# A change to a kernel

A Trainium2 kernel in Tile for eight cores. Each change is traced through the code before it is run; then its result is given, and at the end why.

## The inputs

From the reference program:

~~~python
D_MODEL = 2048
BATCH = 1
SEQ = 256
DEPTH = 1
CHUNK = 64
Q_BLOCK = 128
N_MEM = 256
EPS = 1e-6
ROPE_THETA = 500000.0
FOX_HEADS = 8
FOX_DIM = 128
FOX_W = FOX_HEADS * FOX_DIM
DIFF_HEADS = 4
DIFF_QK_DIM = 64
DIFF_V_DIM = 2 * DIFF_QK_DIM
DIFF_QK_W = DIFF_HEADS * 2 * DIFF_QK_DIM
DIFF_V_W = DIFF_HEADS * DIFF_V_DIM
ROPE_DIM = DIFF_QK_DIM // 4
MEM_HEADS = 4
MEM_DIM = 128
MEM_W = MEM_HEADS * MEM_DIM
D_FF = 5632
IN_SIZES = (FOX_W, FOX_W, FOX_W, FOX_HEADS, DIFF_QK_W, DIFF_QK_W, DIFF_V_W, MEM_W)
D_IN = sum(IN_SIZES)
kernel_name = 'hybrid_gated_fox_diffattn_macaron_block'
_drawn_inputs = setup_float32
def setup_float32(seed: int = 0) -> dict:
    key = jax.random.key(0)
    ks = iter(jax.random.split(key, 48))
    L = DEPTH
    def nrm(shape, fan_in):
        return jax.random.normal(next(ks), shape, jnp.float32) * fan_in ** -0.5
    def gain(n):
        return 1.0 + 0.05 * jax.random.normal(next(ks), (L, n), jnp.float32)
    return {
        'x': jax.random.normal(next(ks), (BATCH, SEQ, D_MODEL), jnp.float32),
        'mem': jax.random.normal(next(ks), (BATCH, N_MEM, D_MODEL), jnp.float32),
        'ffn1_pre_g': gain(D_MODEL),
        'ffn1_w_gate': nrm((L, D_MODEL, D_FF), D_MODEL),
        'ffn1_w_up': nrm((L, D_MODEL, D_FF), D_MODEL),
        'ffn1_w_down': nrm((L, D_FF, D_MODEL), D_FF),
        'ffn1_post_g': gain(D_MODEL),
        'mix_pre_g': gain(D_MODEL),
        'w_in': nrm((L, D_MODEL, D_IN), D_MODEL),
        'fox_f_bias': jax.random.uniform(next(ks), (L, FOX_HEADS), jnp.float32, 1.0, 4.0),
        'diff_lambda_q1': 0.1 * jax.random.normal(next(ks), (L, DIFF_QK_DIM), jnp.float32),
        'diff_lambda_k1': 0.1 * jax.random.normal(next(ks), (L, DIFF_QK_DIM), jnp.float32),
        'diff_lambda_q2': 0.1 * jax.random.normal(next(ks), (L, DIFF_QK_DIM), jnp.float32),
        'diff_lambda_k2': 0.1 * jax.random.normal(next(ks), (L, DIFF_QK_DIM), jnp.float32),
        'diff_head_g': gain(DIFF_V_DIM),
        'mem_norm_g': gain(D_MODEL),
        'w_mem_kv': nrm((L, D_MODEL, 2 * MEM_W), D_MODEL),
        'w_branch_fox': nrm((L, FOX_W, D_MODEL), FOX_W),
        'w_branch_diff': nrm((L, DIFF_V_W, D_MODEL), DIFF_V_W),
        'w_branch_mem': nrm((L, MEM_W, D_MODEL), MEM_W),
        'w_merge_gate': nrm((L, D_MODEL, 3 * D_MODEL), D_MODEL),
        'b_merge_gate': 0.02 * jax.random.normal(next(ks), (L, 3 * D_MODEL), jnp.float32),
        'w_out': nrm((L, D_MODEL, D_MODEL), D_MODEL),
        'mix_post_g': gain(D_MODEL),
        'ffn2_pre_g': gain(D_MODEL),
        'ffn2_w_gate': nrm((L, D_MODEL, D_FF), D_MODEL),
        'ffn2_w_up': nrm((L, D_MODEL, D_FF), D_MODEL),
        'ffn2_w_down': nrm((L, D_FF, D_MODEL), D_FF),
        'ffn2_post_g': gain(D_MODEL),
    }
def setup_float32(seed=0):
    import zlib
    import numpy as np
    out = dict(_drawn_inputs(seed))
    spreads = {}
    factors = {'diff_lambda_q1': 200.0,
     'mem_norm_g': 8.0,
     'b_merge_gate': 8.0,
     'ffn2_post_g': 3.466,
     'diff_lambda_q2': 64.0,
     'diff_lambda_k2': 64.0,
     'diff_head_g': 8.0,
     'fox_f_bias': 3.739}
    for name, (base, spread) in spreads.items():
        noise = np.random.default_rng([zlib.crc32(name.encode()), seed]).standard_normal(out[name].shape)
        drawn = base * np.exp(spread * noise) if base else spread * noise
        out[name] = __import__('jax').numpy.asarray(drawn.astype(out[name].dtype))
    for name, factor in factors.items():
        out[name] = (out[name] * factor).astype(out[name].dtype)
    return out
def setup_inputs():
    return {k: jnp.asarray(v).astype(jnp.bfloat16) for k, v in setup_float32(0).items()}
~~~

## The kernel

This version passes the check below. Parts that the changes do not touch are left out, as marked.

~~~python
import numpy as np
import ml_dtypes
from concourse import mybir
import concourse.bass as bass
BF = mybir.dt.bfloat16
F32 = mybir.dt.float32
AF = mybir.ActivationFunctionType
ALU = mybir.AluOpType
AX = mybir.AxisListType
CORES = ("core_a", "core_b", "hbm")
GROUPS = [list(range(8))]
EPS = 1e-6
NEG = -1e30
P = 128
J = 16
FL = 704
def input_shard_spec():
    col = (None, None, CORES)
    row = (None, CORES, None)
    return {
        "ffn1_w_gate": col,
        "ffn1_w_up": col,
# ... lines 23 to 32 left out
def _tables():
    bf = ml_dtypes.bfloat16
    p = np.arange(P)
    ident = np.eye(P)
    rot = np.zeros((P, P))
    for blk in (0, 64):
        for d in range(8):
            rot[blk + d + 8, blk + d] = -1.0
            rot[blk + d, blk + d + 8] = 1.0
    ones = np.ones((P, P))
    causal = np.where(p[None, :] <= p[:, None], 0.0, NEG)
    sel = (p[:, None] % 16 == np.arange(16)[None, :]).astype(float)
    upper = np.where(p[:, None] <= p[None, :], 1.0, 0.0)
    same_t = (p[:, None] // 8 == p[None, :] // 8) / 2048.0
    cb = np.concatenate([ident, rot, ones, sel, upper, same_t], axis=1).astype(bf)
    pos = np.arange(256, dtype=np.float32)
    inv = (np.float32(500000.0) ** (-np.arange(0, 16, 2, dtype=np.float32) / np.float32(16))).astype(np.float32)
    ang = (pos[:, None] * inv[None, :]).astype(np.float32)
    cos, sin = np.cos(ang).T, np.sin(ang).T
    scal = np.zeros((8, P, 24), np.float32)
    cs = np.zeros((8, P, 2, 256), np.float32)
    um = np.zeros((8, P, 3, P), np.float32)
    for r in range(8):
        cs[r, :, 0] = 1.0
# ... lines 57 to 64 left out
        else:
# ... lines 66 to 71 left out
            scal[r, :, 2] = 1.0
            scal[r, :, 4] = 0.8
            scal[r, :, 5] = -0.5
            um[r, :, 0] = np.where(p[None, :] // 64 <= p[:, None] // 64, 0.0, NEG)
    return dict(
        cb=cb,
        scal=scal.reshape(8 * P, 24),
        cs=cs.reshape(8 * P, 512),
        um=um.reshape(8 * P, 384).astype(bf),
    )
class Interleaver:
    def __init__(self, free_banks):
        self.t = 0.0
        self.events = {}
        self.tasks = []
        self.free_banks = free_banks
    def add(self, gen, prio):
        self.tasks.append([gen, 0.0, None, prio])
    def fire(self, name, delay=0.0):
        self.events[name] = self.t + delay
    def run(self):
        while self.tasks:
            best = None
            for task in self.tasks:
                gen, ready, cond, prio = task
                if cond is not None:
                    if cond[0] == "ev":
                        if cond[1] not in self.events:
                            continue
                        ready = max(ready, self.events[cond[1]])
                    elif len(self.free_banks) < cond[1]:
                        continue
                key = (0, prio) if ready <= self.t else (1, ready)
                if best is None or key < best[0]:
                    best = (key, ready, task)
            assert best is not None, "no task can run"
            _, ready, task = best
            self.t = max(self.t, ready)
            task[2] = None
            try:
                kind, val = next(task[0]); print("IL", round(self.t), task[0].__name__, task[3], kind, val, len(self.free_banks))
            except StopIteration:
                self.tasks.remove(task)
                continue
            if kind == "pe":
                self.t += val
                task[1] = self.t
            elif kind == "wait":
                task[1] = self.t + val
            elif kind == "until":
                task[1] = val
            elif kind == "prio":
                task[3] = val
            else:
                task[1] = self.t
                task[2] = (kind, val)
def kernel(tc, ins, outs):
    engines = {mybir.EngineType.PE, mybir.EngineType.Activation, mybir.EngineType.DVE, mybir.EngineType.SP}
    with tc.sbuf_pool(name="sb", bufs=1) as pool, tc.psum_pool(name="ps", bufs=1) as pp:
        with tc.sbuf_pool(name="wp", bufs=1) as wp:
            with tc.manual_schedule(engines=engines):
                _body(tc, ins, outs, pool, pp, wp)
def _body(tc, ins, outs, pool, pp, wp):
    nc = tc.nc
    out = outs[0]
    tabs = {k: nc.inline_tensor(v, name=f"tab_{k}") for k, v in _tables().items()}
    sp = nc.sync
    gq = nc.gpsimd
    mm = nc.tensor.matmul
    COL = 0.515
    free_banks = list(range(8))
    il = Interleaver(free_banks)
    held = {}
    def bank(shape, name, dt=F32):
        assert free_banks, "no free PSUM bank for " + name
        i = free_banks.pop(0)
        cnt[0] += 1
        t = pp.tile(shape, dt, name=f"{name}_{cnt[0]}", tag=f"b{i}")
        held[id(t)] = (i, t)
        return t
    def free(t):
        free_banks.append(held.pop(id(t))[0])
    cnt = [0]
    def sb(shape, dt, name, tag=None, bufs=None):
        cnt[0] += 1
        n = f"{name}_{cnt[0]}"
        return pool.tile(shape, dt, name=n, tag=tag or n, bufs=bufs)
    def big(name, tag):
        return sb([P, 4096], BF, name, tag=tag)
    def mid(shape, name):
        return sb(shape, BF, name, tag="mid", bufs=3)
    def wt(shape, dt, name, offset):
        cnt[0] += 1
        return wp.tile(shape, dt, name=f"{name}_{cnt[0]}", offset=offset)
    YB = 8 * 4 * FL * 2
    DB = 2 * YB
    table = [None]
    def need(name):
        if table[0] != name:
            nc.scalar.preload_act_table_set(name)
            table[0] = name
    NLE, SILU = "natural_log_exp_and_others", "silu_and_others"
    def act(dst, src, func, **kw):
        if func in (AF.Exp, AF.Ln):
            need(NLE)
        elif func == AF.Silu:
            need(SILU)
        return nc.scalar.activation(dst, src, func, **kw)
    V = nc.vector
    loads = []
    DEPTH = 4
    def load(dst, src, depth=None):
        d = sp.dma_start(out=dst, in_=src)
        loads.append(d)
        if depth and len(loads) > depth:
            tc.add_manual_dep(
                d.ins,
                loads[-1 - depth].ins.name,
                mybir.DependencyInfo(mybir.DependencyClass.Sync, mybir.DependencyReason.DATA),
                reason="short queue ahead of the exchanges",
            )
        return d
    xt = big("x", "bigA")
    xv = xt[:].rearrange("p (h f) -> p h f", h=2)
    xsrc = ins["x"][0].rearrange("(h p) f -> p h f", h=2)
    def load_x(c):
        load(xv[:, :, c * 512 : c * 512 + 512], xsrc[:, :, c * 512 : c * 512 + 512])
# ... lines 199 to 236 left out
    def load_gu(wg, wu, base, order, tiles, depth=None, before=None):
        gv = ins[wg][0].rearrange("(j p) f -> p j f", p=P)
        uv = ins[wu][0].rearrange("(j p) f -> p j f", p=P)
        for c in order:
            if before:
                before(c)
            t = wt([P, 2, 2 * FL], BF, f"{wg}{c}", base + c * 8 * FL)
            for q in (0, 1) if c == 0 and not depth else (slice(0, 2),):
                load(t[:, q, 0:FL], gv[:, 2 * c : 2 * c + 2, :][:, q, :], depth)
                load(t[:, q, FL:], uv[:, 2 * c : 2 * c + 2, :][:, q, :], depth)
            tiles[c] = t
    def load_down(wn, tiles, depth=None):
        for n in range(4):
            t = wt([P, 6, 512], BF, f"{wn}{n}", DB + n * 6144)
            cols = slice(n * 512, n * 512 + 512)
            load(t[64:128, 0, :], ins[wn][0, 0:64, cols], depth)
            wv = ins[wn][0, 64:704, cols].rearrange("(u p) f -> p u f", p=P)
            for u in (0, 2, 4) if depth else (0,):
                n_u = min(2, 5 - u) if depth else 5
                load(t[:, 1 + u : 1 + u + n_u, :], wv[:, u : u + n_u, :], depth)
            tiles[n] = t
    gu1, wd1 = [None] * 8, [None] * 4
    memh = []
    def before_gu1(c):
        if c in (2, 4, 5):
            load_x({2: 1, 4: 2, 5: 3}[c])
        if c == 5:
            for h in range(2):
                t = wt([P, 2048], BF, "mem", YB + 33024 + h * 4096)
                load(t[:], ins["mem"][0, h * 128 : h * 128 + 128, :])
                memh.append(t[:])
# ... lines 268 to 276 left out
    def load_win(slot, n, off):
        for j in range(0, 16, 4):
            load(win[:, j : j + 4, slot * P : slot * P + n], wiv[:, j : j + 4, bass.ds(off, n)], DEPTH)
# ... lines 280 to 321 left out
    free(wps)
    def rstd_into(dst, src):
        act(dst, src, AF.Ln, bias=epst[:])
        act(dst, dst, AF.Exp, scale=-0.5)
    def transpose_step(src, diags, gain, dst, j2, blk):
        ps = bank([P, 2, 256], "tp")
        for q in range(2):
            for h in range(2):
                mm(ps[:, q, h * 128 : h * 128 + 128], lhsT=blk(src[h], j2 * 2 + q), rhs=diags[h][:, 0:P], start=True, stop=True)
        for q in range(2):
            j = j2 * 2 + q
            if q == 0:
                act(dst[:, j, :], ps[:, q, :], AF.Copy, scale=gain[:, j : j + 1])
            else:
                V.tensor_scalar(dst[:, j, :], ps[:, q, :], gain[:, j : j + 1], None, op0=ALU.mult)
        free(ps)
    def gu_lhs(gu, j, m):
        w = gu[j // 2][:, j % 2, :]
        o = 640 if m == 10 else (m % 2) * 768 + (m // 2) * P
        return w[:, o : o + P]
    h1 = big("h1", "bigB")
    h1v = h1[:].rearrange("p (j t) -> p j t", j=J)
# ... lines 344 to 355 left out
    def x_step(j2):
        transpose_step(xs_, idents, g1T, h1v, j2, lambda s, j: s[:, j * P : j * P + P])
        if j2 % 2 == 1:
            c = j2 // 2
            cols = slice(c * 512, c * 512 + 512)
            act(xjk[:, 0:512], xs_[0][:, cols], AF.Square, accum_out=xss[:, 0, c : c + 1])
            V.scalar_tensor_tensor(xjk[:, 1024:1536], xs_[1][:, cols], 1.0, xs_[1][:, cols], op0=ALU.mult, op1=ALU.mult, accum_out=xss[:, 1, c : c + 1])
    def scale_diag(sums, dg):
        xr = sb([P, 2], F32, "xrs")
        V.tensor_reduce(xr[:], sums[:], axis=AX.X, op=ALU.add)
        V.tensor_scalar(xr[:], xr[:], 1.0 / 2048, None, op0=ALU.mult)
        rstd_into(xr[:], xr[:])
        for h in range(2):
            V.tensor_scalar(dg[:, h, :], ident, xr[:, h : h + 1], None, op0=ALU.mult)
    def scale_bcast(dst, dg):
        yield "banks", 1
        rps = bank([P, 2, P], "rbc")
        for h in range(2):
            mm(rps[:, h, :], lhsT=onesf[:], rhs=dg[:, h, :], start=True, stop=True)
        act(dst, rps[:].rearrange("p h t -> p (h t)"), AF.Copy)
        free(rps)
        yield "pe", 500
    def transpose_gains():
        gps = bank([P, 1024], "gps", BF)
        nc.tensor.transpose(gps[:, 0:71], grow[0:71, :], ident[0:71, 0:71])
        V.tensor_copy(gT[:], gps[:, 0:71])
        free(gps)
        V.scalar_tensor_tensor(ag_s[:], hg, scal[:, 4:5], scal[:, 3:4], op0=ALU.mult, op1=ALU.add)
        V.tensor_copy(fbs[:], fb8[:])
# ... lines 385 to 389 left out
    def gate_up(gu, moving, order, ko, ac, sl):
        yield "banks", 3
        bk = [bank([P, 4, P], "gu2") for _ in range(3)]
        def one(m, i):
            mm(
                bk[m // 4][:, m % 4, :],
                lhsT=gu_lhs(gu, order[i], m),
                rhs=moving(order[i]),
                start=(i == 0 and m % 4 == 0),
                stop=(i == J - 1),
                skip_group_check=True,
            )
        for i in range(ko):
            for m in range(11):
                one(m, i)
            yield "pe", 11 * 128 * COL
        need(SILU)
        for b in (2, 0, 1):
            nm = min(4, 11 - 4 * b)
            for m in range(4 * b, 4 * b + nm):
                for i in range(ko, J):
                    one(m, i)
                    if i % 8 == 7:
                        yield "pe", min(8, J - ko) * 128 * COL
            v = bk[b]
            if b == 2:
                act(sl[64:128, 4, :], v[0:64, 0, :], AF.Silu)
                act(sl[0:64, 5, :], v[64:128, 0, :], AF.Silu)
                act(sl[64:128, 5, :], v[0:64, 2, :], AF.Silu)
                V.tensor_tensor(ac[:, 5, :], sl[:, 5, :], v[:, 1, :], op=ALU.mult)
            else:
                k = 2 * b
                act(sl[64:128, k : k + 2, :], v[0:64, 0:4:2, :], AF.Silu)
                act(sl[0:64, k + 1 : k + 3, :], v[64:128, 0:4:2, :], AF.Silu)
                if b == 0:
                    V.tensor_tensor(ac[64:128, 0, :], sl[64:128, 0, :], bk[2][64:128, 2, :], op=ALU.mult)
                    V.tensor_tensor(ac[:, 1, :], sl[:, 1, :], v[:, 1, :], op=ALU.mult)
                else:
                    V.tensor_tensor(ac[:, 2, :], sl[:, 2, :], bk[0][:, 3, :], op=ALU.mult)
                    V.tensor_tensor(ac[:, 3:5, :], sl[:, 3:5, :], v[:, 1:4:2, :], op=ALU.mult)
        for t in bk:
            free(t)
    gbanks = [bank([P, 2, 256], "gu") for _ in range(6)]
    KO = 12
# ... lines 434 to 437 left out
    def gu_mm(j, m, start, stop):
        mm(gbanks[m // 2][:, m % 2, :], lhsT=gu_lhs(gu1, j, m), rhs=h1v[:, j, :], start=start, stop=stop, skip_group_check=True)
    def done(gen):
        for _ in gen:
            pass
# ... lines 443 to 466 left out
    for k in (5, 0, 1, 2, 3, 4):
        nm = 1 if k == 5 else 2
        for m in range(2 * k, 2 * k + nm):
            for j in range(KO, J):
                gu_mm(j, m, False, j == J - 1)
        gu = sb([P, 2, 256], BF, "gus", tag="xg" if k == 5 else ("t1", "t2", "gexp")[k % 3], bufs=1)
        V.tensor_tensor(gu[:, 0:nm, :], gbanks[k][:, 0:nm, :], rbc[:].unsqueeze(1).to_broadcast([P, nm, 256]), op=ALU.mult)
        free(gbanks[k])
# ... lines 475 to 495 left out
    def evac(ps, dst, n):
        o = n * 512
        if n == 3:
            act(dst[:, o : o + 256], ps[:, 0:256], AF.Copy)
            V.tensor_copy(dst[:, o + 256 : o + 512], ps[:, 256:512])
        elif n % 2 == 1:
            act(dst[:, o : o + 512], ps[:], AF.Copy)
        else:
            V.tensor_copy(dst[:, o : o + 512], ps[:])
        free(ps)
    def down(actv, wd, h, arrive=None):
        part = sb([P, 2048], BF, "part", tag="xch", bufs=4)
        recv = sb([P, 2048], BF, "recv", tag="xch", bufs=4)
        for n in range(4):
            if arrive:
                yield "until", arrive(n)
            yield "banks", 1
            ps = bank([P, 512], "dn")
            for k in range(6):
                p0 = 64 if k == 0 else 0
                mm(ps[:], lhsT=actv[p0:, k, :], rhs=wd[n][p0:, k, :], start=(k == 0), stop=(k == 5))
                if k == 2:
                    yield "pe", 3 * 512 * COL
            evac(ps, part, n)
            if n == 3:
                all_to_all(part, recv, h)
            yield "pe", 3 * 512 * COL
        return recv
    def all_to_all(part, recv, h):
        with tc.collective(replica_groups=GROUPS, shared_outs=[recv[:]], sems=1, stream=f"a2a{h}") as cc:
            (r,) = cc.sems
            inc = 0
            for i in range(2):
                cols = slice(i * 1024, i * 1024 + 1024)
                inc += cc.remote_dma_broadcast_einops(
                    recv[:, cols], part[:, cols], remote_sem=r, rearrange="R (S p) f -> S (R p) f", sizes=dict(S=8, p=16)
                )
            cc.wait_inc(r, inc, acquire=[recv[:]])
    def all_gather(dst, src, stream):
        with tc.collective(replica_groups=GROUPS, shared_outs=[dst], sems=1, stream=stream) as cc:
            (r,) = cc.sems
            inc = cc.remote_dma_broadcast_einops(dst, src, remote_sem=r, repeat="R p f -> S p R f")
            cc.wait_inc(r, inc, acquire=[dst])
    A2A_NS, AG_NS = 4800, 4000
    def square_sum(src, name):
        sq = sb([P, 256], BF, name, tag="sq", bufs=2)
        act(sq[:], src, AF.Square)
        yield "wait", 600
        yield "banks", 1
        ps = bank([P, 512], "ms")
        for j in range(J):
            mm(ps[:, 0:16], lhsT=mean2048[:], rhs=sq[:, j * 16 : j * 16 + 16], start=(j == 0), stop=(j == J - 1))
        r = sb([P, 16], F32, "rstd", tag="rstd", bufs=4)
        rstd_into(r[:], ps[:, 0:16])
        free(ps)
        yield "pe", 250
        return r
    def bc_j(r):
        return r[:].unsqueeze(1).to_broadcast([P, 16, 16])
    def bc_t(g):
        return g.unsqueeze(2).to_broadcast([P, 16, 16])
    def jt(ap):
        return ap.rearrange("p (j t) -> p j t", j=16)
    def post_norm(recv, xres, gpost, gpre, factor, name):
        yield "banks", 2
        ps = bank([P, 512], "rs")
        for j in range(J):
            mm(ps[:, j * 16 : j * 16 + 16], lhsT=recv[:, j * P : j * P + P], rhs=sel, start=True, stop=True)
        yield "pe", 250
        y = ps[:, 0:256]
        yg = sb([P, 256], F32, "yg", tag="yg", bufs=1)
        V.scalar_tensor_tensor(jt(yg[:]), jt(y), factor, bc_t(gpost), op0=ALU.mult, op1=ALU.mult)
        r = yield from square_sum(y, "sqa")
        free(ps)
        xn = sb([P, 256], F32, name, tag=name, bufs=1)
        V.tensor_tensor(jt(yg[:]), jt(yg[:]), bc_j(r), op=ALU.mult)
        V.tensor_tensor(xn[:], yg[:], xres, op=ALU.add)
        yield "wait", 1300
        xg = sb([P, 256], F32, "xg", tag="xg", bufs=1)
        V.tensor_tensor(jt(xg[:]), jt(xn[:]), bc_t(gpre), op=ALU.mult)
        r2 = yield from square_sum(xn[:], "sqb")
        hb = sb([P, 256], BF, "hb", tag="hb", bufs=2)
        V.tensor_tensor(jt(hb[:]), jt(xg[:]), bc_j(r2), op=ALU.mult)
        return xn, hb
    hmix = big("hmix", "bigB")
    hmv = hmix[:].rearrange("p (h r j t) -> p h r j t", h=2, r=8, j=16)
    kmem = sb([P, 256], BF, "kmemb")
    vmem = sb([P, 2, P], BF, "vmemb")
    a_s, b_s = scal[:, 2:3], scal[:, 3:4]
    lsc = sb([P, 4], F32, "lsc")
    def memory():
        mT = big("mT", "bigA")
        mTv = mT[:].rearrange("p (j t) -> p j t", j=J)
        for j2 in range(8):
            yield "banks", 1
            ps = bank([P, 2, 256], "tp")
            for q in range(2):
                for h in range(2):
                    blk = memh[h].rearrange("t (p j) -> t j p", j=J)[:, 2 * j2 + q, :]
                    mm(ps[:, q, h * P : h * P + P], lhsT=blk, rhs=ident, start=True, stop=True)
            if j2 % 2 == 0:
                act(mTv[:, 2 * j2 : 2 * j2 + 2, :], ps[:], AF.Copy)
            else:
                V.tensor_copy(mTv[:, 2 * j2 : 2 * j2 + 2, :], ps[:])
            free(ps)
            yield "pe", 4 * 128 * COL
            yield "wait", 200
        yield from scale_bcast(rmem[:], mdg)
        yield "wait", 500
        yield "banks", 1
        kps = bank([P, 512], "kmem")
        for j in range(J):
            mm(kps[:, 0:256], lhsT=wkv[:, j, :], rhs=mTv[:, j, :], start=(j == 0), stop=(j == J - 1))
            if j % 4 == 3:
                yield "pe", 4 * 256 * COL
        mine = sb([P, 256], BF, "kvmine", tag="hb", bufs=2)
        V.tensor_tensor(mine[:], kps[:, 0:256], rmem[:], op=ALU.mult)
        free(kps)
        every = mid([P, 8, 256], "kvall")
        all_gather(every[:], mine[:], "m")
        lw = sb([1, 2, 64], F32, "lw")
        V.tensor_tensor(lw[:], lamv[:, 0:4:2, :], lamv[:, 1:4:2, :], op=ALU.mult)
        ls = sb([1, 2], F32, "ls")
        V.tensor_reduce(ls[:], lw[:], axis=AX.X, op=ALU.add)
        act(ls[:], ls[:], AF.Exp)
        lam1 = sb([1, 1], F32, "lam1")
        V.scalar_tensor_tensor(lam1[:], ls[:, 0:1], 0.2, ls[:, 1:2], op0=ALU.add, op1=ALU.subtract)
        yield "wait", 1500
        yield "banks", 1
        lps = bank([P, 512], "lam")
        mm(lps[:, 0:1], lhsT=onesf[0:1, :], rhs=lam1[:], start=True, stop=True)
        lam = sb([P, 1], F32, "lam")
        V.tensor_scalar(lam[:], lps[:, 0:1], a_s, None, op0=ALU.mult)
        free(lps)
        V.scalar_tensor_tensor(lsc[:, 3:4], lam[:], -1.0, lam[:], op0=ALU.mult, op1=ALU.max)
        V.tensor_scalar(lsc[:, 3:4], lsc[:, 3:4], 1.0, None, op0=ALU.max)
        V.reciprocal(lsc[:, 0:1], lsc[:, 3:4])
        V.scalar_tensor_tensor(lsc[:, 1:2], lam[:], -1.0, lsc[:, 0:1], op0=ALU.mult, op1=ALU.mult)
        V.scalar_tensor_tensor(lsc[:, 2:3], lsc[:, 0:1], EPS, lsc[:, 0:1], op0=ALU.mult, op1=ALU.mult)
        yield "wait", AG_NS
        yield "prio", URGENT
        vpid = V.partition_id()
        head = V.snap(vpid % 4)
        V.tensor_scalar(kmem[:], every[:, bass.ds(head, 1), :].rearrange("p o k -> p (o k)"), a_s, None, op0=ALU.mult)
        vt = sb([P, 256], BF, "vt", tag="vt")
        V.tensor_scalar(vt[:], every[:, bass.ds(head + 4, 1), :].rearrange("p o k -> p (o k)"), a_s, None, op0=ALU.mult)
        yield "wait", 500
        yield "banks", 1
        vps = bank([P, 8, P], "vt", BF)
        for h in range(2):
            nc.tensor.transpose(vps[:, h, :], vt[:, h * P : h * P + P], ident)
        V.tensor_copy(vmem[:], vps[:, 0:2, :])
        free(vps)
        il.fire("mem")
    k0 = sb([P, 256], BF, "k0")
    k1 = sb([P, 256], BF, "k1")
    v0 = sb([P, 2, P], BF, "v0")
    v1 = sb([P, 2, P], BF, "v1")
    lfb = [None, None]
    FS = 128.0**-0.5
    def project(h):
        if h == 1:
            yield "ev", "mem"
        hv = hmv[:, h]
        hc = mid([P, J, P], "hc")
# ... lines 661 to 666 left out
        def qk(ps, m, slot):
            for j in range(J):
                mm(ps[:, m, :], lhsT=win[:, j, slot * P : slot * P + P], rhs=hv[:, :, j, :], start=(j == 0), stop=(j == J - 1))
                if j % 8 == 7:
                    yield "pe", 8 * 128 * COL
        yield from qk(ps0, 0, 0)
        yield from qk(ps0, 1, 2)
# ... lines 674 to 680 left out
        for j in range(J):
            mm(vps[:, 0:264], lhsT=hc[:, j, :], rhs=win[:, j, 4 * P : 6 * P + 8], start=(j == 0), stop=(j == J - 1))
            if j % 4 == 3:
                yield "pe", 4 * 264 * COL
        mm(rps[:, 0:256], lhsT=rotm, rhs=raw[:].rearrange("p a t -> p (a t)"), start=True, stop=True)
        yield "pe", 256 * COL
        z8 = sb([P, 8], F32, "z8", tag="z8", bufs=2)
        V.tensor_tensor(z8[:], vps[:, 256:264], fbs[:], op=ALU.add)
        z = sb([P, 8], F32, "z", tag="z", bufs=2)
        V.scalar_tensor_tensor(z[:, 0:8], z8[:], -1.0, z8[:], op0=ALU.mult, op1=ALU.max)
        act(z[:, 0:8], z[:, 0:8], AF.Exp, scale=-1.0)
        act(z[:, 0:8], z[:, 0:8], AF.Ln, bias=1.0)
# ... lines 693 to 705 left out
        lf = sb([P, 2, P], F32, f"lf{h}")
        for sl in range(2):
            V.tensor_scalar(lf[:, sl, :], onesf[:], zr[:, sl : sl + 1], None, op0=ALU.mult)
        lfb[h] = lf
        yield from qk(ps1, 0, 1)
        yield from qk(ps1, 1, 3)
        q1 = sb([P, P], BF, "q1", tag="q1", bufs=2)
        act(q1[:], ps1[:, 0, :], AF.Copy, scale=FS)
        free(ps0)
        yield "ev", "mem"
        V.scalar_tensor_tensor(k1[:, h * P : h * P + P], ps1[:, 1, :], b_s, kmem[:, h * P : h * P + P], op0=ALU.mult, op1=ALU.add)
        V.scalar_tensor_tensor(v1[:, h, :], vps[:, 128:256], b_s, vmem[:, h, :], op0=ALU.mult, op1=ALU.add)
        free(ps1)
        free(vps)
        if h == 1:
            il.fire("projected")
        yield "wait", 1000
        return q1, qu
    def softmax(ps, nk, nm):
        mx = sb([P, 1], F32, "mx", tag="mx" + nm, bufs=2)
        V.tensor_reduce(mx[:], ps, axis=AX.X, op=ALU.max, negate=True)
        pr = sb([P, 256], BF, "pr", tag="pr" + nm, bufs=2)
        rs = sb([P, 2], F32, "rs", tag="rs" + nm, bufs=2)
        act(pr[:, 0:nk], ps, AF.Exp, bias=mx[:], accum_out=rs[:, 0:1])
        return pr, rs
    def diag(rs, scalar, nm):
        V.reciprocal(rs[:, 1:2], rs[:, 0:1])
        dg = sb([P, P], BF, "dga", tag="dga" + nm, bufs=2)
        if scalar is None:
            V.tensor_scalar(dg[:], ident, rs[:, 1:2], None, op0=ALU.mult)
        else:
            V.tensor_scalar(dg[:], ident, rs[:, 1:2], scalar, op0=ALU.mult, op1=ALU.mult)
        return dg
    def attend(h, q1, qu):
        y = sb([P, 2, P], BF, "y", tag="ymine", bufs=2)
        nk = P * (h + 1)
        kw = dict(skip_group_check=True)
        def forget(ps, slot):
            if h == 1:
                mm(ps[:, 0:P], lhsT=lfb[0][:, slot, :], rhs=upper, start=False, stop=False, **kw)
                mm(ps[:, P:256], lhsT=lfb[0][:, slot, :], rhs=onesf[:], start=False, stop=False, **kw)
            mm(ps[:, nk - P : nk], lhsT=lfb[h][:, slot, :], rhs=upper, start=False, stop=True, **kw)
        yield "banks", 2
        ups = bank([P, 2, 256], "ul")
        for m in range(2):
            mm(ups[:, m, 0:nk], lhsT=qu[:, m, :], rhs=k0[:, 0:nk], start=(m == 0), stop=False, **kw)
            mm(ups[:, m, nk - P : nk], lhsT=ident, rhs=umt[:, 0, :], start=False, stop=(m == 1), **kw)
        forget(ups[:, 0, :], 0)
        fps = bank([P, 512], "fl")
        if h == 0:
            mm(fps[:, 0:P], lhsT=q1[:], rhs=k1[:, 0:P], start=True, stop=False, **kw)
            mm(fps[:, P:256], lhsT=q1[:], rhs=kmem[:, P:256], start=False, stop=False, **kw)
            mm(fps[:, 0:256], lhsT=ident, rhs=umt[:, 1:3, :].rearrange("p a t -> p (a t)"), start=False, stop=False, **kw)
        else:
            mm(fps[:, 0:256], lhsT=q1[:], rhs=k1[:], start=True, stop=False, **kw)
            mm(fps[:, P:256], lhsT=ident, rhs=umt[:, 1, :], start=False, stop=False, **kw)
        forget(fps, 1)
        yield "pe", 1024 * COL + 900
        u0, r0 = softmax(ups[:, 0, 0:nk], nk, "u0")
        u1, r1 = softmax(ups[:, 1, 0:nk], nk, "u1")
        fp, rf = softmax(fps[:, 0:256], 256, "f")
        d0 = diag(r0, lsc[:, 0:1], "u0")
        d1 = diag(r1, lsc[:, 1:2], "u1")
        df = diag(rf, None, "f")
        free(ups)
        free(fps)
        yield "wait", 2400
        yield "banks", 2
        pt = bank([P, 2, P], "pt")
        for b in range(h + 1):
            mm(pt[:, b, :], lhsT=u0[:, b * P : b * P + P], rhs=d0[:], start=True, stop=False)
            mm(pt[:, b, :], lhsT=u1[:, b * P : b * P + P], rhs=d1[:], start=False, stop=True)
        pu = sb([P, 2, P], BF, "pu", tag="pu", bufs=2)
        V.tensor_copy(pu[:, 0 : h + 1, :], pt[:, 0 : h + 1, :])
        free(pt)
        ptf = bank([P, 2, P], "ptf")
        for b in range(2):
            mm(ptf[:, b, :], lhsT=fp[:, b * P : b * P + P], rhs=df[:], start=True, stop=True)
        pf = sb([P, 2, P], BF, "pf", tag="pf", bufs=2)
        act(pf[:], ptf[:], AF.Copy)
        free(ptf)
        yield "pe", 6 * 128 * COL
        yield "wait", 600
        yield "banks", 2
        yps = bank([P, P], "y")
        for b in range(h + 1):
            mm(yps[:], lhsT=v0[:, b, :], rhs=pu[:, b, :], start=(b == 0), stop=(b == h))
        yfps = bank([P, P], "yf")
        for b in range(2):
            vv = vmem[:, 1, :] if (h == 0 and b == 1) else v1[:, b, :]
            mm(yfps[:], lhsT=vv, rhs=pf[:, b, :], start=(b == 0), stop=(b == 1))
        yield "pe", 4 * 128 * COL
        sq = sb([P, P], BF, "squ", tag="squ", bufs=2)
        act(sq[:], yps[:], AF.Square)
        V.tensor_copy(y[:, 1, :], yfps[:])
        free(yfps)
        yield "prio", URGENT - 1
        yield "wait", 400
        yield "banks", 1
        msp = bank([P, 512], "msu")
        mm(msp[:, 0:P], lhsT=mean128[:], rhs=sq[:], start=True, stop=True)
        rr = sb([P, P], F32, "rr", tag="rr", bufs=1)
        act(rr[:], msp[:, 0:P], AF.Ln, bias=lsc[:, 2:3])
        act(rr[:], rr[:], AF.Exp, scale=scal[:, 5:6])
        free(msp)
        V.scalar_tensor_tensor(y[:, 0, :], yps[:], ag_s[:], rr[:], op0=ALU.mult, op1=ALU.mult)
        free(yps)
        yall = mid([P, 8, 256], "yall")
        all_gather(yall[:], y[:].rearrange("p a t -> p (a t)"), f"ag{h}")
        yield "prio", URGENT + h
        yield "wait", 1500 + AG_NS
        return yall
    gate_out = [[None, None], [None, None]]
    def gates(h):
        hv = hmv[:, h]
        yield "ev", f"hmix{h}"
        for m in range(2):
            yield "banks", 2
            ps = bank([P, 3, P], "gt")
            for i in range(3):
                for j in range(J):
                    mm(ps[:, i, :], lhsT=wgate[i][:, j, m * P : m * P + P], rhs=hv[:, :, j, :], start=(j == 0), stop=(j == J - 1))
                    if j % 8 == 7:
                        yield "pe", 8 * 128 * COL
            e = sb([P, 3, P], F32, "gexp", tag="gexp", bufs=1)
            for i in range(3):
                V.tensor_scalar(e[:, i, :], ps[:, i, :], bmT[:, 2 * i + m : 2 * i + m + 1], -43.0, op0=ALU.add, op1=ALU.max)
            free(ps)
            act(e[:], e[:], AF.Exp, scale=-1.0)
            act(e[:], e[:], AF.Ln, bias=1.0)
            g = sb([P, 3, P], BF, "gate", tag="gate", bufs=4)
            act(g[:], e[:], AF.Exp, scale=-1.0)
            gate_out[h][m] = g
            il.fire(f"gates{h}{m}")
    def merge(h, yall):
        mg = sb([P, 2, P], BF, "mg", tag="mg", bufs=2)
        br = []
        for m in range(2):
            yield "banks", 2
            ps = bank([P, 3, P], "br")
            for i, (f, n) in enumerate([(0, 8), (8, 4), (12, 4)]):
                for k in range(n):
                    r, sl = (k // 2, k % 2) if i == 0 else (4 + k, i - 1)
                    mm(ps[:, i, :], lhsT=wbr[:, f + k, m * P : m * P + P], rhs=yall[:, r, sl * P : sl * P + P], start=(k == 0), stop=(k == n - 1))
                yield "pe", n * 128 * COL
            br.append(ps)
        for m in range(2):
            yield "ev", f"gates{h}{m}"
            pr = sb([P, 3, P], F32, "mprod", tag="gexp", bufs=1)
            V.tensor_tensor(pr[:], br[m][:], gate_out[h][m][:], op=ALU.mult)
            free(br[m])
            V.tensor_tensor(pr[:, 0, :], pr[:, 0, :], pr[:, 1, :], op=ALU.add)
            V.tensor_tensor(mg[:, m, :], pr[:, 0, :], pr[:, 2, :], op=ALU.add)
        yield "wait", 1500
        if h == 1:
            yield "ev", "sent1"
        part = sb([P, 2048], BF, "pmix", tag="xch", bufs=4)
        recv = sb([P, 2048], BF, "rmix", tag="xch", bufs=4)
        for n in range(4):
            yield "banks", 1
            ps = bank([P, 512], "wo")
            for m in range(2):
                mm(ps[:], lhsT=mg[:, m, :], rhs=wo[:, m, n * 512 : n * 512 + 512], start=(m == 0), stop=(m == 1))
            evac(ps, part, n)
            if n == 3:
                all_to_all(part, recv, h)
            yield "pe", 1024 * COL
        return recv
    gfin = wt([P, 256], F32, "gfin", 43520)
    URGENT, BULK = 0, 10
    def half(h):
        yield "prio", BULK + h
        yield "wait", 1300
        rc = yield from down(act1[:, :, h * P : h * P + P], wd1, h)
        yield "prio", URGENT + h
        yield "wait", A2A_NS
        x1, hb = yield from post_norm(rc, xT[:, h * 256 : h * 256 + 256], gcol["ffn1_post_g"], gcol["mix_pre_g"], 0.5, f"x1{h}")
        all_gather(hmix[:, h * 2048 : h * 2048 + 2048].rearrange("p (r f) -> p r f", r=8), hb[:], f"ag{h}")
        il.fire(f"hmix{h}", 1000 + AG_NS)
        yield "wait", 1000 + AG_NS
        yield "prio", URGENT + 4 + h
        q = yield from project(h)
        yield "prio", URGENT + h
        yall = yield from attend(h, *q)
        rc = yield from merge(h, yall)
        yield "wait", A2A_NS
        x2, hb = yield from post_norm(rc, x1[:], gcol["mix_post_g"], gcol["ffn2_pre_g"], 1.0, f"x2{h}")
        if h == 0:
            h2s.append(big("h2", "bigA"))
        h2 = h2s[0]
        all_gather(h2[:, h * 2048 : h * 2048 + 2048].rearrange("p (r f) -> p r f", r=8), hb[:], f"ag{h}")
        if h == 0:
            il.fire("sent1")
        xs = sb([P, 2, 16, 8], F32, "xs", tag="xs", bufs=1)
        act(xs[:], x2[:].rearrange("p (c b t) -> p b t c", c=8, b=2), AF.Copy)
        if h == 0:
            V.tensor_scalar(gfin[:], gfin_b[:], 0.5, None, op0=ALU.mult)
            nc.gpsimd.memset(selc[:], 0.0)
            for c in range(8):
                nc.gpsimd.tensor_copy(selc[:, c, :].rearrange("p (t k) -> p t k", k=8)[:, :, c], sel)
        yield "wait", 1000
        yield "banks", 1
        ps = bank([P, 2, P], "xr")
        for b in range(2):
            nc.tensor.transpose(ps[:, b, :], xs[:, b].rearrange("p t c -> p (t c)"), identf)
        xr = sb([P, 256], F32, "xr", tag=f"x1{h}", bufs=1)
        act(xr[:], ps[:].rearrange("p b d -> p (b d)"), AF.Copy)
        free(ps)
        yield "pe", 430
        yield "wait", AG_NS
        yield "prio", BULK + h
        hv = h2[:].rearrange("p (h r j t) -> p h r j t", h=2, r=8, j=16)[:, h]
        order = [2 * c + q for c in range(7, -1, -1) for q in range(2)]
        yield from gate_up(gu2, lambda j: hv[:, :, j, :], order, 12 if h == 0 else 0, act2[:, h], sil[:, h])
        need(NLE)
        yield "wait", 900
        rc = yield from down(act2[:, h], wd2, h)
        yield "prio", URGENT + 2 + h
        yield "wait", A2A_NS
        yield "banks", 2
        ps = bank([P, 512], "fin")
        for c in range(8):
            mm(ps[:, 0:256], lhsT=selc[:, c, :], rhs=rc[:, c * 256 : c * 256 + 256], start=(c == 0), stop=(c == 7))
        yield "pe", 2048 * COL
        jk = sb([P, 256], BF, "jk2", tag="sq", bufs=2)
        ss = sb([P, 1], F32, "ssf", tag="ssf", bufs=2)
        act(jk[:], ps[:, 0:256], AF.Square, accum_out=ss[:])
        yg = sb([P, 256], F32, "ygf", tag="yg", bufs=1)
        V.tensor_tensor(yg[:], ps[:, 0:256], gfin[:], op=ALU.mult)
        free(ps)
        yield "wait", 700
        sps = bank([P, 512], "sst")
        mm(sps[:, 0:1], lhsT=same_t, rhs=ss[:], start=True, stop=True)
        yield "pe", 300
        r = sb([P, 1], F32, "rf", tag="rf", bufs=2)
        rstd_into(r[:], sps[:, 0:1])
        free(sps)
        ob = sb([P, 256], BF, "ob", tag="hb", bufs=2)
        V.scalar_tensor_tensor(ob[:], yg[:], r[:], xr[:], op0=ALU.mult, op1=ALU.add)
        fin = mid([P, 8, 256], "finall")
        all_gather(fin[:], ob[:], f"ag{h}")
        sp.dma_start(
            out=out[0, h * 128 : h * 128 + 128, :].rearrange("(r t) (c d) -> (t c) r d", r=8, c=8),
            in_=fin[:],
        )
    def ffn2_loads():
        yield "ev", "mem"
        load_gu("ffn2_w_gate", "ffn2_w_up", YB, range(7, 5, -1), gu2, 3)
        yield "ev", "projected"
        load_gu("ffn2_w_gate", "ffn2_w_up", YB, range(5, -1, -1), gu2, 3)
        load_down("ffn2_w_down", wd2, DEPTH)
    h2s = []
    act2 = sb([P, 2, 6, P], BF, "act2", tag="acts")
    il.add(ffn2_loads(), -1)
    il.add(half(0), 0)
    il.add(half(1), 1)
    il.add(memory(), BULK + 0.5)
    il.add(gates(0), BULK + 2)
    il.add(gates(1), BULK + 3)
    il.run()
~~~

## The check

Each version is built for the chip and then run in the instruction-level simulator with its race detector on. The run must end, and the outputs must be finite and agree with the reference within bounds. A version can fail by a data race, a semaphore race, a deadlock, NaN or inf, wrong values, a read of memory that it has not written, or a refusal by the build. The simulator fills memory that was never written with NaN and refuses most reads of bytes that still belong to an earlier tile. Tile gives a tile its slot at its first write; tiles of one tag take their slots in the order in which the code first writes them, while other ready work may be reordered; a deadlock over slots is found when the kernel is built.

## Change 1, to the kernel above

~~~diff
--- before.py
+++ after.py
@@ -85,11 +85,19 @@
         self.events = {}
         self.tasks = []
         self.free_banks = free_banks
+        self.clock = {"act": 0.0, "dve": 0.0}
+        self.chain = 0.0
+    def op(self, engine, ns):
+        end = max(self.clock[engine], self.chain) + ns
+        self.clock[engine] = end
+        self.chain = end + 130.0
     def add(self, gen, prio):
         self.tasks.append([gen, 0.0, None, prio])
     def fire(self, name, delay=0.0):
-        self.events[name] = self.t + delay
+        self.events[name] = max(self.t, self.chain) + delay
     def run(self):
+        for e in self.clock:
+            self.clock[e] = 0.0
         while self.tasks:
             best = None
             for task in self.tasks:
@@ -107,6 +115,7 @@
             assert best is not None, "no task can run"
             _, ready, task = best
             self.t = max(self.t, ready)
+            self.chain = self.t + 100.0
             task[2] = None
             try:
                 kind, val = next(task[0]); print("IL", round(self.t), task[0].__name__, task[3], kind, val, len(self.free_banks))
@@ -116,6 +125,8 @@
             if kind == "pe":
                 self.t += val
                 task[1] = self.t
+            elif kind == "sync":
+                task[1] = self.chain + val
             elif kind == "wait":
                 task[1] = self.t + val
             elif kind == "until":
@@ -125,6 +136,20 @@
             else:
                 task[1] = self.t
                 task[2] = (kind, val)
+def _cols(*aps):
+    sizes = [int(np.prod(a.shape[1:])) for a in aps if hasattr(a, "shape")]
+    return max(sizes, default=0)
+class Counted:
+    def __init__(self, engine, il):
+        self.engine, self.il = engine, il
+    def __getattr__(self, name):
+        call = getattr(self.engine, name)
+        def counted(*args, **kw):
+            n = _cols(*args)
+            if n:
+                self.il.op("dve", 70.0 + 1.04 * n)
+            return call(*args, **kw)
+        return counted
 def kernel(tc, ins, outs):
     engines = {mybir.EngineType.PE, mybir.EngineType.Activation, mybir.EngineType.DVE, mybir.EngineType.SP}
     with tc.sbuf_pool(name="sb", bufs=1) as pool, tc.psum_pool(name="ps", bufs=1) as pp:
@@ -169,6 +194,7 @@
     def need(name):
         if table[0] != name:
             nc.scalar.preload_act_table_set(name)
+            il.op("act", 1280.0)
             table[0] = name
     NLE, SILU = "natural_log_exp_and_others", "silu_and_others"
     def act(dst, src, func, **kw):
@@ -176,8 +202,9 @@
             need(NLE)
         elif func == AF.Silu:
             need(SILU)
+        il.op("act", 90.0 + 0.85 * _cols(src))
         return nc.scalar.activation(dst, src, func, **kw)
-    V = nc.vector
+    V = Counted(nc.vector, il)
     loads = []
     DEPTH = 4
     def load(dst, src, depth=None):
@@ -536,11 +563,11 @@
             (r,) = cc.sems
             inc = cc.remote_dma_broadcast_einops(dst, src, remote_sem=r, repeat="R p f -> S p R f")
             cc.wait_inc(r, inc, acquire=[dst])
-    A2A_NS, AG_NS = 4800, 4000
+    A2A_NS, AG_NS = 4000, 4000
     def square_sum(src, name):
         sq = sb([P, 256], BF, name, tag="sq", bufs=2)
         act(sq[:], src, AF.Square)
-        yield "wait", 600
+        yield "sync", 100
         yield "banks", 1
         ps = bank([P, 512], "ms")
         for j in range(J):
@@ -570,7 +597,7 @@
         xn = sb([P, 256], F32, name, tag=name, bufs=1)
         V.tensor_tensor(jt(yg[:]), jt(yg[:]), bc_j(r), op=ALU.mult)
         V.tensor_tensor(xn[:], yg[:], xres, op=ALU.add)
-        yield "wait", 1300
+        yield "sync", 0
         xg = sb([P, 256], F32, "xg", tag="xg", bufs=1)
         V.tensor_tensor(jt(xg[:]), jt(xn[:]), bc_t(gpre), op=ALU.mult)
         r2 = yield from square_sum(xn[:], "sqb")
@@ -599,9 +626,8 @@
                 V.tensor_copy(mTv[:, 2 * j2 : 2 * j2 + 2, :], ps[:])
             free(ps)
             yield "pe", 4 * 128 * COL
-            yield "wait", 200
         yield from scale_bcast(rmem[:], mdg)
-        yield "wait", 500
+        yield "sync", 0
         yield "banks", 1
         kps = bank([P, 512], "kmem")
         for j in range(J):
@@ -620,7 +646,7 @@
         act(ls[:], ls[:], AF.Exp)
         lam1 = sb([1, 1], F32, "lam1")
         V.scalar_tensor_tensor(lam1[:], ls[:, 0:1], 0.2, ls[:, 1:2], op0=ALU.add, op1=ALU.subtract)
-        yield "wait", 1500
+        yield "sync", 100
         yield "banks", 1
         lps = bank([P, 512], "lam")
         mm(lps[:, 0:1], lhsT=onesf[0:1, :], rhs=lam1[:], start=True, stop=True)
@@ -632,14 +658,14 @@
         V.reciprocal(lsc[:, 0:1], lsc[:, 3:4])
         V.scalar_tensor_tensor(lsc[:, 1:2], lam[:], -1.0, lsc[:, 0:1], op0=ALU.mult, op1=ALU.mult)
         V.scalar_tensor_tensor(lsc[:, 2:3], lsc[:, 0:1], EPS, lsc[:, 0:1], op0=ALU.mult, op1=ALU.mult)
-        yield "wait", AG_NS
         yield "prio", URGENT
+        yield "sync", AG_NS - 1000
         vpid = V.partition_id()
         head = V.snap(vpid % 4)
         V.tensor_scalar(kmem[:], every[:, bass.ds(head, 1), :].rearrange("p o k -> p (o k)"), a_s, None, op0=ALU.mult)
         vt = sb([P, 256], BF, "vt", tag="vt")
         V.tensor_scalar(vt[:], every[:, bass.ds(head + 4, 1), :].rearrange("p o k -> p (o k)"), a_s, None, op0=ALU.mult)
-        yield "wait", 500
+        yield "sync", 100
         yield "banks", 1
         vps = bank([P, 8, P], "vt", BF)
         for h in range(2):
@@ -719,7 +745,7 @@
         free(vps)
         if h == 1:
             il.fire("projected")
-        yield "wait", 1000
+        yield "sync", 0
         return q1, qu
     def softmax(ps, nk, nm):
         mx = sb([P, 1], F32, "mx", tag="mx" + nm, bufs=2)
@@ -760,7 +786,8 @@
             mm(fps[:, 0:256], lhsT=q1[:], rhs=k1[:], start=True, stop=False, **kw)
             mm(fps[:, P:256], lhsT=ident, rhs=umt[:, 1, :], start=False, stop=False, **kw)
         forget(fps, 1)
-        yield "pe", 1024 * COL + 900
+        yield "pe", 1024 * COL
+        yield "wait", 100
         u0, r0 = softmax(ups[:, 0, 0:nk], nk, "u0")
         u1, r1 = softmax(ups[:, 1, 0:nk], nk, "u1")
         fp, rf = softmax(fps[:, 0:256], 256, "f")
@@ -769,7 +796,7 @@
         df = diag(rf, None, "f")
         free(ups)
         free(fps)
-        yield "wait", 2400
+        yield "sync", 0
         yield "banks", 2
         pt = bank([P, 2, P], "pt")
         for b in range(h + 1):
@@ -784,8 +811,7 @@
         pf = sb([P, 2, P], BF, "pf", tag="pf", bufs=2)
         act(pf[:], ptf[:], AF.Copy)
         free(ptf)
-        yield "pe", 6 * 128 * COL
-        yield "wait", 600
+        yield "sync", 0
         yield "banks", 2
         yps = bank([P, P], "y")
         for b in range(h + 1):
@@ -800,7 +826,7 @@
         V.tensor_copy(y[:, 1, :], yfps[:])
         free(yfps)
         yield "prio", URGENT - 1
-        yield "wait", 400
+        yield "sync", 0
         yield "banks", 1
         msp = bank([P, 512], "msu")
         mm(msp[:, 0:P], lhsT=mean128[:], rhs=sq[:], start=True, stop=True)
@@ -813,7 +839,7 @@
         yall = mid([P, 8, 256], "yall")
         all_gather(yall[:], y[:].rearrange("p a t -> p (a t)"), f"ag{h}")
         yield "prio", URGENT + h
-        yield "wait", 1500 + AG_NS
+        yield "sync", AG_NS
         return yall
     gate_out = [[None, None], [None, None]]
     def gates(h):
@@ -831,8 +857,11 @@
             for i in range(3):
                 V.tensor_scalar(e[:, i, :], ps[:, i, :], bmT[:, 2 * i + m : 2 * i + m + 1], -43.0, op0=ALU.add, op1=ALU.max)
             free(ps)
+            yield "sync", 0
             act(e[:], e[:], AF.Exp, scale=-1.0)
+            yield "sync", 0
             act(e[:], e[:], AF.Ln, bias=1.0)
+            yield "sync", 0
             g = sb([P, 3, P], BF, "gate", tag="gate", bufs=4)
             act(g[:], e[:], AF.Exp, scale=-1.0)
             gate_out[h][m] = g
@@ -856,9 +885,8 @@
             free(br[m])
             V.tensor_tensor(pr[:, 0, :], pr[:, 0, :], pr[:, 1, :], op=ALU.add)
             V.tensor_tensor(mg[:, m, :], pr[:, 0, :], pr[:, 2, :], op=ALU.add)
-        yield "wait", 1500
-        if h == 1:
-            yield "ev", "sent1"
+            yield "sync", 0
+        yield "sync", 0
         part = sb([P, 2048], BF, "pmix", tag="xch", bufs=4)
         recv = sb([P, 2048], BF, "rmix", tag="xch", bufs=4)
         for n in range(4):
@@ -878,17 +906,17 @@
         yield "wait", 1300
         rc = yield from down(act1[:, :, h * P : h * P + P], wd1, h)
         yield "prio", URGENT + h
-        yield "wait", A2A_NS
+        yield "sync", A2A_NS
         x1, hb = yield from post_norm(rc, xT[:, h * 256 : h * 256 + 256], gcol["ffn1_post_g"], gcol["mix_pre_g"], 0.5, f"x1{h}")
         all_gather(hmix[:, h * 2048 : h * 2048 + 2048].rearrange("p (r f) -> p r f", r=8), hb[:], f"ag{h}")
-        il.fire(f"hmix{h}", 1000 + AG_NS)
-        yield "wait", 1000 + AG_NS
+        il.fire(f"hmix{h}", AG_NS)
+        yield "sync", AG_NS
         yield "prio", URGENT + 4 + h
         q = yield from project(h)
         yield "prio", URGENT + h
         yall = yield from attend(h, *q)
         rc = yield from merge(h, yall)
-        yield "wait", A2A_NS
+        yield "sync", A2A_NS
         x2, hb = yield from post_norm(rc, x1[:], gcol["mix_post_g"], gcol["ffn2_pre_g"], 1.0, f"x2{h}")
         if h == 0:
             h2s.append(big("h2", "bigA"))
@@ -903,7 +931,7 @@
             nc.gpsimd.memset(selc[:], 0.0)
             for c in range(8):
                 nc.gpsimd.tensor_copy(selc[:, c, :].rearrange("p (t k) -> p t k", k=8)[:, :, c], sel)
-        yield "wait", 1000
+        yield "sync", 100
         yield "banks", 1
         ps = bank([P, 2, P], "xr")
         for b in range(2):
@@ -917,11 +945,11 @@
         hv = h2[:].rearrange("p (h r j t) -> p h r j t", h=2, r=8, j=16)[:, h]
         order = [2 * c + q for c in range(7, -1, -1) for q in range(2)]
         yield from gate_up(gu2, lambda j: hv[:, :, j, :], order, 12 if h == 0 else 0, act2[:, h], sil[:, h])
+        yield "sync", 0
         need(NLE)
-        yield "wait", 900
         rc = yield from down(act2[:, h], wd2, h)
         yield "prio", URGENT + 2 + h
-        yield "wait", A2A_NS
+        yield "sync", A2A_NS
         yield "banks", 2
         ps = bank([P, 512], "fin")
         for c in range(8):
@@ -933,7 +961,7 @@
         yg = sb([P, 256], F32, "ygf", tag="yg", bufs=1)
         V.tensor_tensor(yg[:], ps[:, 0:256], gfin[:], op=ALU.mult)
         free(ps)
-        yield "wait", 700
+        yield "sync", 0
         sps = bank([P, 512], "sst")
         mm(sps[:, 0:1], lhsT=same_t, rhs=ss[:], start=True, stop=True)
         yield "pe", 300
~~~

### Trace

1. Hunks, in the diff's order.
 - Interleaver: adds `clock`, `chain`, `op`, the kind "sync" and a new time for `fire`. It runs only in Python, and it decides the program order on PE, ACT, DVE and SP.
 - `Counted` wraps `nc.vector`. `need` and `act` call `il.op`.
 - `A2A_NS` becomes 4000. Many "wait" values become "sync" in square_sum, post_norm, memory, project, attend and half.
 - attend: the 900 leaves the "pe" yield. Two waits around pt/ptf and yps become one "sync". No bank changes.
 - gates: three new `yield "sync", 0` between the writes of `e` (tag "gexp", bufs=1) and the three ACT calls.
 - merge: one sync per `m`. `yield "ev", "sent1"` goes, ahead of part/recv (tag "xch", bufs=4).
 - half: `hmix` fires at chain + 4000. A sync comes before `need(NLE)` after gate_up.

2. Is `Counted` legal Python? `V.partition_id()` has no arguments, so `_cols()` returns 0 and no op is counted. `V.snap(vpid % 4)` passes a register expression. If it has no `shape`, the list is empty. For tiles and APs, `shape[1:]` gives integers, including `every[:, bass.ds(head, 1), :]` with 1 and 256. The call itself is forwarded unchanged, so no instruction is altered.

3. Does `il.op` before `run` leave bad state? `run` resets both clocks, and `self.chain = self.t + 100.0` is set at each resume. Code before `run` that drains generators ignores the kinds. "sync" sets `task[1] = self.chain + val`, a finite number. Closed.

4. Can a shorter estimate cause a race? Tile derives dependencies from tile accesses, and collectives carry `acquire=[...]`, so time estimates order issue but do not replace semaphores. An early issue only stalls a queue. The real danger is program order within a queue combined with slots of one tag.

5. "xch" without `sent1`. First writes in order, in the printed lines: ffn1 h0 part/recv, ffn1 h1, then the merges. Merge h1 would take the slots of ffn1 h1, whose last readers are the `rs` matmuls in post_norm of half 1, issued before that half's project. Those reads precede merge(1) in the same generator. The streams `a2a0` and `a2a1` are distinct. `fire("sent1")` is left with no listener, which is harmless. No cycle is found here.

6. "gexp" in merge. `pr` is written and last read (`mg[:, m, :]`) before the new `yield "sync", 0`, so `pr` is never open over a yield. The slot is freed by DVE work alone.

7. "gexp" in gates. Before the change, `e` was written by DVE and read by Exp, Ln and Exp with no yield, so no other task could write a "gexp" tile between. Now three yields stand while `e` is open. Two gates tasks exist, and both use the single slot. Question: can gates(1) write its `e` and issue an ACT instruction on it before gates(0) issues its last Exp?

8. The consequence, if so. Let e0 belong to gates(0) and e1 to gates(1). DVE's first write of e1 must wait for e0's release, which needs every accessor, including `act(g[:], e[:], AF.Exp, scale=-1.0)` of gates(0). The Trainium skill calls the ScalarE queue strict FIFO, and `manual_schedule` covers Activation. If ACT's order is ..., Exp(e1), ..., g(e0), then Exp(e1) waits for DVE, DVE waits for g(e0), and g(e0) stands behind Exp(e1). That is a cycle.

9. Are both gates live together? gates(0) waits for `hmix0` and gates(1) for `hmix1`. Their priorities are 12 and 13. project runs at 4 or 5, memory at 10.5 and down at 10 or 11, so all outrank them. After hmix0, project(0) has four qk runs of 2 × 527 plus 16 × 264 × 0.515 ≈ 2175, about 6.5 µs of PE at priority 4 in the printed lines. down(1), about 6.3 µs at priority 11, and memory also precede gates(0). So gates(0) gets its PE time late, and hmix1 may well have fired before it ends. Part of project is left out, so the exact instant is not formed.

10. Interleave with both live. Each `m` of a gate is six PE steps of 8 × 128 × 0.515 = 527 ns.
 - gates(0) m=0 writes e0 and yields. Suppose that gates(1) starts on PE and has filled five of its steps when the three syncs have run out.
 - gates(0) m=1 then takes PE for six steps (priority 12 beats 13).
 - At t0 it writes its next e: three DVE ops of 70 + 133 = 203. chain = t0 + 100 + 3 × 333 ≈ t0 + 1099, dve clock ≈ t0 + 969.
 - gates(1) now has one step left: it writes e1 at about t0 + 527. Its first op starts at the dve clock 969 and ends 1172, and its sync is ready near 1172 + 666 + 130 ≈ t0 + 1968.

11. The other side. gates(0)'s first Exp issues at about t0 + 1099: chain = 1099 + 100 + 90 + 326 + 130 = 1745. Ln issues at 1745: chain ≈ 2391. The last Exp issues at 2391. gates(1)'s Exp(e1) is ready at 1968, before 2391. At that moment gates(0) is not ready, so the key `(1, ready)` picks gates(1), whose ready time is the earlier, unless more urgent work advances t. ACT then reads Exp(e0), Ln(e0), Exp(e1), g(e0), which is the cycle of step 8.

12. Does another task reach the same fault? While gates(0) m=1 or gates(1) holds `e` open, a ready urgent task wins at every turn, for example project(1) at priority 5 yielding "pe" steps that are ready at once. merge(0), after `gates00`, can write `pr` (same tag) on DVE in that window. `pr` then waits for the open e, everything later on DVE waits behind it, and any ACT instruction fed by that DVE work (softmax's Exp with `bias=mx[:]`, or an evac behind `mg`) put before the open task's last Exp closes a second cycle. Several interleavings lead there, so the hazard does not hang on one timing.

13. Other places, briefly. Banks: every "sync" before a `bank()` is followed by "banks", save the one before `sst`; `sst`, `fps`, `ptf` and `yfps` follow an earlier reservation. `sst` is taken after a yield without a request, as in the code before; a shortage would trip the assert. `ps` is freed just before that yield, so at least one bank was returned. `yg` and `xg` (bufs=1) are open over syncs in post_norm for either half; they already were, with longer waits. No operand, dtype or address changed.

14. Weighing. Values and rules are untouched, and semaphores are still Tile's. The fault met first would be the single "gexp" slot held open over three new yields, where strict FIFO on ACT, in the order that `manual_schedule` keeps, and the order of first writes form a wait cycle that the build detects. It depends on the interleaving, part of which rests on left-out lines, so it is likely rather than certain. The forecast is a deadlock.

Verdict before the run: it deadlocks (chance of passing: 33 in 100).

### Result

The version deadlocked.

~~~text
concourse.bass_interp.DeadlockException: Deadlock detected!
Tile gexp_203_1344 (needed by I-1345, InstTensorScalarPtr from kernel.py::151) is waiting for a slot of tag 'gexp' of pool 'sb' (bufs=1); all of that tag's slots are held by gexp_201_1291.
If the tiles on a line above must be live at the same time, raise bufs= for their tag or give some of them another tag.
Core 0, ins I-1346, InstTensorScalarPtr from kernel.py::151 deadlocked waiting for instruction I-1345, InstTensorScalarPtr from kernel.py::151 to start in instruction I-1346
Core 0, ins I-1347, InstTensorScalarPtr from kernel.py::151 deadlocked waiting for instruction I-1345, InstTensorScalarPtr from kernel.py::151 to start in instruction I-1347
Core 0, ins I-1418, InstRemoteDMABroadcastHostgenTriggerAnt from kernel.py::564 deadlocked waiting for instruction I-1393, InstTensorCopy from kernel.py::151 to complete in instruction I-1418
Core 0, ins I-1418, InstRemoteDMABroadcastHostgenTriggerAnt from kernel.py::564 deadlocked waiting for instruction I-1414, InstTensorScalarPtr from kernel.py::151 to complete in instruction I-1418
Core 0, ins I-1419, InstRemoteWaitInc from kernel.py::565 deadlocked waiting for instruction I-1418, InstRemoteDMABroadcastHostgenTriggerAnt from kernel.py::564 to complete in instruction I-1419
~~~

## Trying a fix

Steps 7 to 11 found it: gexp_203_1344 and gexp_201_1291 are both the gates tile e, and I-1345 is its DVE write. The three new yields must go; bufs=2 leaves merge's pr exposed. Without sent1, post_norm's single yg and xg risk the same overlap, so post_norm(1) must wait.

~~~diff
--- before.py
+++ after.py
@@ -858,9 +858,6 @@
                 V.tensor_scalar(e[:, i, :], ps[:, i, :], bmT[:, 2 * i + m : 2 * i + m + 1], -43.0, op0=ALU.add, op1=ALU.max)
             free(ps)
-            yield "sync", 0
             act(e[:], e[:], AF.Exp, scale=-1.0)
-            yield "sync", 0
             act(e[:], e[:], AF.Ln, bias=1.0)
-            yield "sync", 0
             g = sb([P, 3, P], BF, "gate", tag="gate", bufs=4)
             act(g[:], e[:], AF.Exp, scale=-1.0)
@@ -918,4 +915,6 @@
         rc = yield from merge(h, yall)
         yield "sync", A2A_NS
+        if h == 1:
+            yield "ev", "sent1"
         x2, hb = yield from post_norm(rc, x1[:], gcol["mix_post_g"], gcol["ffn2_pre_g"], 1.0, f"x2{h}")
         if h == 0:
~~~

Each gates e is written and last read between two yields, as is merge's pr, so no gexp tile stays open while another task issues. The event is fired by half 0 alone, and half 1 holds no PSUM bank while it waits, so it adds no cycle. No tile grows. The remaining risk is the altered interleaving: a bank taken without a request, or another bufs=1 tile such as yg or xs that the first deadlock hid. Chance of passing: 80 in 100.

The patched version passed the check.

The run confirms that the patched version passes; it was not run on a chip. Removing the three yields cures the gexp fault but gives up the change's pacing between the ACT calls in `gates`. "The three new yields must go" is too strong: by the code, a tag per half for `e`, with merge's `pr` on another, should keep them if SBUF has room; that was not run. The `sent1` wait is unproven, was never tested alone, and orders more than the message requires.

## Why change 1 failed

By the check's rules a tile takes its slot at its first write, and with `bufs=1` that write waits for the last read of the tile before it. `manual_schedule` makes ScalarE and VectorE issue in the order written, so a read written behind a dependent of the waiting write never comes. The message names the two tiles and the waiting DVE write; it does not print which ACT instruction stands in front of the held tile's last read, so that link is inferred. It may be an Exp on the second `e`, or an ACT instruction fed by DVE work queued behind I-1345. Before change 1, no yield between write and last read protected these lines.

On a chip. The build stops while the instructions are being ordered, so no program exists and nothing reaches a chip.

The trace in hindsight. Steps 7 and 8 decided it. The times in 10 and 11 recount (1099, 1968, 1745, 2391), but they assume an interleaving that partly rests on left-out lines. The names `gexp_201` and `gexp_203` show that one other tile was made between the two, which the interleaving of steps 10 and 11 does not contain, so the build met another order of the same kind.

Step 1, false in a detail: "Two waits around pt/ptf and yps". The one "sync" after `free(ptf)` replaces a "pe" yield of 6 * 128 * COL, which advanced `self.t`, and a "wait" of 600.

Step 5, false: "whose last readers are the `rs` matmuls" holds for `recv` only; `part` is last read by its broadcast. The patched version still writes merge(1)'s `part` and `recv` without waiting for `sent1` and passes, which bears out the step's finding on "xch".

Step 13, false: "they already were, with longer waits". In `square_sum` the old wait was 600; in its first call in `post_norm` the new one is at least 100 + 336 + 130 + 308 + 130 + 100 ≈ 1104, and the 1300 fell while neither tile was open. The patched version keeps these syncs, and its `sent1` wait puts the `post_norm` of half 1 after merge behind that of half 0.

Step 12's merge variant cannot occur in the patched version: `e` is no longer open over a yield.

To carry over. When a change inserts yields into an interleaved task, list every tile whose first write and last read now straddle a yield. Then check whether other tasks, of the same generator or of another that shares the tag, can ask for more slots than `bufs` gives while it is open, and whether an instruction that waits for their write, or for work queued behind it, can be issued ahead of the open tile's last read on the same queue.
